# A change to a kernel

A Trainium2 kernel in Tile. Each change is traced through the code before it is run; then its result is given, and at the end why.

## The inputs

From the reference program:

~~~python
D_MODEL = 1024
BATCH = 1
SEQ = 512
DEPTH = 1
GRID_W = 64
CTX_LEN = 256
EPS = 1e-6
MLSTM_HEADS = 4
MLSTM_DH = 128
MLSTM_W = MLSTM_HEADS * MLSTM_DH
MLSTM_GATES = 2 * 2 * MLSTM_HEADS
MLSTM_CHUNK = 128
ATTN_Q_HEADS = 8
ATTN_KV_HEADS = 2
ATTN_GROUP = ATTN_Q_HEADS // ATTN_KV_HEADS
ATTN_DH = 64
ATTN_Q_W = ATTN_Q_HEADS * ATTN_DH
ATTN_KV_W = ATTN_KV_HEADS * ATTN_DH
WINDOW = 128
ATTN_BLOCK = 128
ROPE_BASE = 10000.0
ROPE_AXIS_FREQS = ATTN_DH // 4
N_BRANCH = 2
IN_SIZES = (MLSTM_W, MLSTM_W, MLSTM_W, MLSTM_W, MLSTM_GATES,
            ATTN_Q_W, ATTN_KV_W, ATTN_KV_W, N_BRANCH * D_MODEL)
D_IN = 4 * MLSTM_W + MLSTM_GATES + ATTN_Q_W + 2 * ATTN_KV_W + N_BRANCH * D_MODEL
PEER_HEADS = 8
PEER_N_KEYS = 128
PEER_N_EXPERTS = PEER_N_KEYS * PEER_N_KEYS
PEER_KEY_DIM = 256
PEER_HALF = PEER_KEY_DIM // 2
PEER_TOPK = 16
PEER_BLOCK = 128
kernel_name = 'hybrid_mlstm_swa_peer_dit_block'
_drawn_inputs = setup_inputs
def setup_inputs(seed: int = 0) -> dict:
    key = jax.random.key(seed)
    ks = jax.random.split(key, 24)
    f32 = jnp.float32
    def nrm(k, shape, s):
        return jax.random.normal(k, shape, f32) * s
    gate_base = jnp.tile(jnp.concatenate([jnp.zeros((MLSTM_HEADS,), f32),
                                          jnp.linspace(3.0, 6.0, MLSTM_HEADS, dtype=f32)]), 2)
    return {
        'x': nrm(ks[0], (BATCH, SEQ, D_MODEL), 1.0),
        'c': nrm(ks[1], (BATCH, D_MODEL), 1.0),
        'ctx': nrm(ks[2], (BATCH, CTX_LEN, D_MODEL), 1.0),
        'c_ctx': nrm(ks[3], (D_MODEL,), 1.0),
        'w_ada': nrm(ks[4], (DEPTH, D_MODEL, 6 * D_MODEL), D_MODEL ** -0.5),
        'b_ada': nrm(ks[5], (DEPTH, 6 * D_MODEL), 0.02),
        'norm_mix_g': 1.0 + nrm(ks[6], (DEPTH, D_MODEL), 0.02),
        'norm_ffn_g': 1.0 + nrm(ks[7], (DEPTH, D_MODEL), 0.02),
        'w_in': nrm(ks[8], (DEPTH, D_MODEL, D_IN), D_MODEL ** -0.5),
        'b_mgates': gate_base + nrm(ks[9], (DEPTH, MLSTM_GATES), 0.1),
        'mlstm_norm_g': 1.0 + nrm(ks[10], (DEPTH, MLSTM_W), 0.02),
        'attn_q_norm_g': 1.0 + nrm(ks[11], (DEPTH, ATTN_DH), 0.02),
        'attn_k_norm_g': 1.0 + nrm(ks[12], (DEPTH, ATTN_DH), 0.02),
        'attn_sink': nrm(ks[13], (DEPTH, ATTN_Q_HEADS), 0.5),
        'w_branch_m': nrm(ks[14], (DEPTH, MLSTM_W, D_MODEL), MLSTM_W ** -0.5),
        'w_branch_a': nrm(ks[15], (DEPTH, ATTN_Q_W, D_MODEL), ATTN_Q_W ** -0.5),
        'w_out': nrm(ks[16], (DEPTH, D_MODEL, D_MODEL), D_MODEL ** -0.5),
        'peer_w_query': nrm(ks[17], (DEPTH, D_MODEL, PEER_HEADS * PEER_KEY_DIM), D_MODEL ** -0.5),
        'peer_sub_keys': nrm(ks[18], (DEPTH, PEER_HEADS, 2, PEER_N_KEYS, PEER_HALF), PEER_HALF ** -0.5),
        'peer_u': nrm(ks[19], (DEPTH, PEER_N_EXPERTS, D_MODEL), D_MODEL ** -0.5),
        'peer_v': nrm(ks[20], (DEPTH, PEER_N_EXPERTS, D_MODEL), 0.5),
    }
def setup_inputs(seed=0):
    import zlib
    import numpy as np
    out = dict(_drawn_inputs(seed))
    spreads = {}
    factors = {'mlstm_norm_g': 11.234,
     'attn_q_norm_g': 8.0,
     'attn_k_norm_g': 8.0,
     'attn_sink': 8.0,
     'norm_ffn_g': 4.604}
    for name, (base, spread) in spreads.items():
        noise = np.random.default_rng([zlib.crc32(name.encode()), seed]).standard_normal(out[name].shape)
        drawn = base * np.exp(spread * noise) if base else spread * noise
        out[name] = __import__('jax').numpy.asarray(drawn.astype(out[name].dtype))
    for name, factor in factors.items():
        out[name] = (out[name] * factor).astype(out[name].dtype)
    return out
~~~

## The kernel

This version passes the check below. Parts that the changes do not touch are left out, as marked.

~~~python
import math
from contextlib import ExitStack
import numpy as np
import concourse.bass as bass
import concourse.tile as tile
from concourse import mybir
import concourse._compat as _compat
def _warn_once_fixed(msg, *args, **kwargs):
    kwargs.pop("level", None)
_compat.warn_once_per_call_stack = _warn_once_fixed
_compat.log.warn_once_per_call_stack = _warn_once_fixed
try:
# ... lines 13 to 16 left out
F32 = mybir.dt.float32
F32R = mybir.dt.float32r
F16 = mybir.dt.float16
I32 = mybir.dt.int32
U32 = mybir.dt.uint32
AF = mybir.ActivationFunctionType
ALU = mybir.AluOpType
AX = mybir.AxisListType
PSUM = bass.MemoryType.PSUM
T, TC, D = 512, 256, 1024
NB, NCB = 4, 2
EPS = 1e-6
NEG = -1e30
# ... lines 30 to 36 stand in the diff
    def dump(name, t):
        if dbg is not None and name in dbg:
            nc.sync.dma_start(dbg[name], t)
    def dump2(name, pr):
        if dbg is not None and name in dbg:
            for i in range(2):
                a = pr.t[i]
                nc.sync.dma_start(dbg[name][:, 4 * i:4 * i + 4], a if a.dtype == F32 else a.bitcast(F32))
    cst = ctx.enter_context(tc.tile_pool(name="cst", bufs=1))
    def load_const(name, shape):
        t = cst.tile(shape, F32, name="c_" + name)
        nc.sync.dma_start(t, A[name])
        return t
    def split(hi, lo, src):
        S.activation(hi, src, AF.Copy)
        V.tensor_tensor(out=lo, in0=src, in1=hi.bitcast(F32), op=ALU.subtract)
    gen = ctx.enter_context(tc.tile_pool(name="gen", bufs=GEN))
    wk = ctx.enter_context(tc.tile_pool(name="wk", bufs=2))
    wp = ctx.enter_context(tc.tile_pool(name="wp", bufs=3))
    dr = ctx.enter_context(tc.tile_pool(name="dr", bufs=1, space=bass.MemoryType.DRAM))
    ps1 = ctx.enter_context(tc.tile_pool(name="ps1", bufs=6, space=PSUM))
    ps2 = ctx.enter_context(tc.tile_pool(name="ps2", bufs=1, space=PSUM))
    def ga(shape, dt, name):
        return gen.tile(shape, dt, name=name, tag="A")
    def wb(shape, dt, name):
        return wk.tile(shape, dt, name=name, tag="B", bufs=WKB)
    def pst(shape, name="ps"):
        return ps1.tile(shape, F32, name=name, tag="ps")
    class Pair:
        def __init__(self, dt, n, name):
            self.t = [ga([128, 4, n], dt, name + str(i)) for i in range(2)]
        def __getitem__(self, i):
            k = i[1]
            return self.t[k // 4][(i[0], k % 4) + tuple(i[2:])]
    mod = cst.tile([128, 48], F32, name="mod")
    modc = cst.tile([128, 16], F32, name="modc")
    ident = load_const("ident", [128, 128])
    ones = cst.tile([128, 128], F32, name="ones")
# ... lines 75 to 81 stand in the diff
        S.activation(sig, silp[i], AF.Sigmoid)
        V.tensor_tensor(out=silp[i], in0=silp[i], in1=sig, op=ALU.mult)
    xT = Pair(F32, T, "xT")
    for i in range(2):
        nc.sync.dma_start(xT.t[i], A["xT"][:, 4 * i:4 * i + 4])
    xcT = ga([128, 8, TC], F32, "xcT")
    nc.sync.dma_start(xcT, A["ctxT"])
    b_ada = load_const("b_ada", [128, 48])
    g_mix = load_const("g_mix", [128, 8])
    g_ffn = load_const("g_ffn", [128, 8])
# ... lines 92 to 102 stand in the diff
        ada(j)
    V.tensor_tensor(out=mod[:, :16], in0=mod[:, :16], in1=b_ada[:, :16], op=ALU.add)
    V.tensor_tensor(out=modc, in0=modc, in1=b_ada[:, :16], op=ALU.add)
    def scale_gain(name, sc, g):
        a = cst.tile([128, 8], F32, name=name)
        V.scalar_tensor_tensor(out=a, in0=sc, scalar=1.0, in1=g, op0=ALU.add, op1=ALU.mult)
        return a
    a1 = scale_gain("a1", mod[:, 8:16], g_mix)
    ac1 = scale_gain("ac1", modc[:, 8:16], g_mix)
    def rms_rows(src, n):
        p = pst([128, n])
        for k in range(8):
            sq = wb([128, n], F32, "sq")
            G.tensor_tensor(out=sq, in0=src[:, k], in1=src[:, k], op=ALU.mult)
            PE.matmul(p, ones, sq, start=(k == 0), stop=(k == 7))
        r = wb([128, n], F32, "rr")
        S.activation(r, p, AF.Sqrt, bias=epsc, scale=1.0 / D)
        rr = wb([128, n], F32, "rr")
        V.reciprocal(out=rr, in_=r)
        return rr
    def modulate(src, r, a, sh, hi, lo, n, hook=None):
        for k in range(8):
            t = wb([128, n], F32, "t")
            V.tensor_tensor(out=t, in0=src[:, k], in1=r, op=ALU.mult)
            h = wb([128, n], F32, "hm")
            V.tensor_scalar(h, t, a[:, k:k + 1], sh[:, k:k + 1], op0=ALU.mult, op1=ALU.add)
            split(hi[:, k], lo[:, k], h)
# ... lines 130 to 134 left out
    hchi, hclo = ga([128, 8, TC], F32R, "hchi"), ga([128, 8, TC], F32R, "hclo")
# ... lines 136 to 139 left out
    def wtiles(src, col, n):
        for kt in range(4):
            raw = wp.tile([128, 2, n], F32, name="wraw", tag="wraw", bufs=WR)
            nc.sync.dma_start(raw, src[kt * 256:(kt + 1) * 256, col:col + n].rearrange("(a p) n -> p a n", p=128))
            whi = wp.tile([128, 2, n], F32R, name="whi", tag="whi", bufs=WH)
            wlo = wp.tile([128, 2, n], F32R, name="wlo", tag="wlo", bufs=WH)
            split(whi, wlo, raw)
            yield kt, whi, wlo
    def mm3(p, sh, sl, mh, ml, first, last):
        PE.matmul(p, sh, mh, start=first, stop=False)
        PE.matmul(p, sl, mh, start=False, stop=False)
        PE.matmul(p, sh, ml, start=False, stop=last)
# ... lines 152 to 154 left out
        for kt, whi, wlo in wtiles(A["w_in"], col, n):
# ... lines 156 to 170 left out
    _, px = project(cX, 272, [], range(6))
    gk = cst.tile([128, 6, 16], F32, name="gk")
    bg = load_const("b_mgates", [128, 16])
    akv = ga([128, 6, 256], F32, "akv")
    for b in range(6):
        S.activation(akv[:, b], px[b][:, :256], AF.Copy)
        V.tensor_tensor(out=gk[:, b], in0=px[b][:, 256:272], in1=bg, op=ALU.add)
    kT = ga([128, NH, T], F32, "kT")
    ktok = ga([128, NB, NH, DH], F32, "ktok")
    kvc_ = ga([128, 2056], F32, "kvc")
    kvc = kvc_[:, 0:1024].rearrange("p (b n) -> p b n", b=NCB)
    vL = ga([128, NB, NH, 129], F32, "vL")
    vC = kvc_[:, 1024:2056].rearrange("p (b h n) -> p b h n", b=NCB, h=NH)
    pf, pt = project(cK, 512, range(4), (4, 5))
    for h in range(4):
        S.activation(kT[:, h], pf[h], AF.Copy, scale=KSCALE)
    for b in (4, 5):
        V.tensor_scalar(kvc[:, b - 4], pt[b], KSCALE, None, op0=ALU.mult)
    _, pt = project(cV, 512, [], range(6))
    V.memset(vL[:, :, :, 128:129], 1.0)
    V.memset(vC[:, :, :, 128:129], 1.0)
    for b in range(6):
        dst = vL[:, b] if b < 4 else vC[:, b - 4]
        src = pt[b].rearrange("p (h d) -> p h d", h=4)
        if b % 2:
            V.tensor_copy(dst[:, :, 0:128], src)
        else:
            S.activation(dst[:, :, 0:128], src, AF.Copy)
    for b in range(4):
        p = pst([128, 4, 128])
        for h in range(4):
            PE.transpose(p[:, h], kT[:, h, b * 128:b * 128 + 128], ident)
        V.tensor_copy(ktok[:, b], p)
# ... lines 204 to 210 stand in the diff
    V.memset(zz, 0.0)
    gv = gk.rearrange("p b (d k h) -> p b d k h", d=2, k=2)
    sg = wk.tile([128, 6, 2, 4], F32, name="sg", bufs=1)
    sg2 = wk.tile([128, 6, 2, 4], F32, name="sg2", bufs=1)
    for d in range(2):
        S.activation(sg[:, :, d], gv[:, :, d, 1], AF.Abs)
        V.tensor_copy(zz[:, :, d, 0, d * 4:d * 4 + 4], gv[:, :, d, 0])
    S.activation(sg, sg, AF.Exp, scale=-1.0)
    S.activation(sg, sg, AF.Ln, bias=1.0)
    for d in range(2):
        V.tensor_scalar(sg2[:, :, d], gv[:, :, d, 1], 0.0, None, op0=ALU.min)
        V.tensor_tensor(out=zz[:, :, d, 1, d * 4:d * 4 + 4], in0=sg2[:, :, d], in1=sg[:, :, d], op=ALU.subtract)
    rowt = ga([8, 2, 768], F32, "rowt")
    rowt2 = ga([8, 2, 768], F32, "rowt2")
    for kind in range(2):
        r = rowt[:, kind]
        for c0, c1 in ((0, 4), (4, 6)):
            p = pst([8, (c1 - c0) * 128])
            for c in range(c0, c1):
                o = p[:, (c - c0) * 128:(c - c0 + 1) * 128]
                PE.matmul(o, zz[:, fwd_order[c], 0, kind], ident, start=True, stop=False)
                PE.matmul(o, zz[:, bwd_order[c], 1, kind], rev, start=False, stop=True)
# ... lines 233 to 235 left out
    zrow = cst.tile([8, 128], F32, name="zrow")
    V.memset(zrow, 0.0)
    for c in range(6):
        s = slice(c * 128, c * 128 + 128)
        V.tensor_tensor_scan(out=cb[:, s], data0=lf[:, s], data1=zrow, initial=0.0, op0=ALU.add, op1=ALU.add)
    RR = ga([128, 768], F32, "RR")
    V.memset(RR, 0.0)
    ee, nM, il, wl = (RR[32 * i:32 * i + 8] for i in range(4))
    er = li
    V.tensor_tensor(out=er, in0=li, in1=cb, op=ALU.subtract)
    V.tensor_copy(ee, er)
    ms = cst.tile([8, 8], F32, name="ms")
    V.memset(ms[:, 0:1], 0.0)
    for c in range(6):
        s = slice(c * 128, c * 128 + 128)
        last = slice(c * 128 + 127, c * 128 + 128)
        V.tensor_tensor_scan(out=Mx[:, s], data0=er[:, s], data1=er[:, s], initial=ms[:, c:c + 1],
                             op0=ALU.max, op1=ALU.max)
        V.tensor_tensor(out=ms[:, c + 1:c + 2], in0=Mx[:, last], in1=cb[:, last], op=ALU.add)
# ... lines 255 to 262 stand in the diff
        PE.matmul(p[:, c], RR[:, c * 128:c * 128 + 128], selT, start=True, stop=True)
    V.tensor_copy(cpos, p)
    dec = cst.tile([128, 6, 2, 4], F32, name="dec")
    p = pst([128, 6, 32])
    PE.matmul(p, lastp, cpos, start=True, stop=True)
    S.activation(dec, p.rearrange("p c (d q h) -> p c d q h", d=2, q=4)[:, :, :, 2], AF.Exp)
    ct = cst.tile([128, 6, 2, 4, 4], F32, name="ct")
    cposv = cpos.rearrange("p c (d q h) -> p c d q h", d=2, q=4)
    V.tensor_copy(ct[:, 4:6, 0], cposv[:, 0:2, 0])
    V.tensor_copy(ct[:, 0:4, 0], cposv[:, 2:6, 0])
    p = pst([128, 6, 16])
    PE.matmul(p, rev, cpos[:, :, 16:32], start=True, stop=True)
    pv = p.rearrange("p c (q h) -> p c q h", q=4)
    for c in range(6):
        V.tensor_copy(ct[:, bwd_order[c], 1], pv[:, c])
    wgt = cst.tile([128, 6, 2, 4], F32, name="wgt")
    inter = cst.tile([128, 4, 2, 4], F32, name="inter")
    enm = cst.tile([128, 4, 2, 4], F32, name="enm")
    S.activation(wgt, ct[:, :, :, 3], AF.Exp)
    S.activation(inter, ct[:, 0:4, :, 2], AF.Exp)
    for d in range(2):
        V.tensor_tensor(out=enm[:, :, d], in0=ct[:, 0:4, d, 0], in1=ct[:, 0:4, d, 1], op=ALU.add)
        V.tensor_tensor(out=enm[:, :, d], in0=enm[:, :, d], in1=gv[:, 0:4, d, 0], op=ALU.subtract)
# ... lines 286 to 296 stand in the diff
    for h in range(4):
        pS = pst([128, 4, 128])
        for c in range(4):
            s = slice(c * 128, c * 128 + 128)
            PE.matmul(pS[:, c], kT[:, h, s], qT[:, h, s], start=True, stop=True)
        for d in range(2):
            pD = pst([128, 4, 128])
            for c in range(4):
                PE.matmul(pD[:, c], ct[:, c, d, 1, h:h + 1].to_broadcast([128, 128]), ident, start=True, stop=True)
            dm = wb([128, 4, 128], F32, "dm")
            V.tensor_tensor(out=dm, in0=pD, in1=mmask[:, d:d + 1].to_broadcast([128, 4, 128]), op=ALU.add)
            for c in range(4):
                S.activation(dm[:, c], dm[:, c], AF.Exp, bias=ct[:, c, d, 0, h:h + 1])
            V.tensor_tensor(out=dm, in0=pS, in1=dm, op=ALU.mult)
            order = (fwd_order, bwd_order)[d]
            Cst = None
            for i, b in enumerate(order):
                vv = vL[:, b, h] if b < 4 else vC[:, b - 4, h]
                if b < 4:
                    pN = pst([128, 2, 256])
                    s = slice(b * 128, b * 128 + 128)
                    PE.matmul(pN[:, 0, 0:129], dm[:, b], vv, start=True, stop=True)
                    PE.matmul(pN[:, 1, 0:129], qT[:, h, s], Cst, start=True, stop=True)
                    S.activation(num[d][:, b, h], pN[:, 1, 0:129], AF.Copy, scale=inter[:, b, d, h:h + 1])
                    V.tensor_tensor(out=num[d][:, b, h], in0=pN[:, 0, 0:129], in1=num[d][:, b, h], op=ALU.add)
# ... lines 322 to 324 left out
                kw = wk.tile([128, 128], F32, name="kw", tag="kw", bufs=3)
                G.tensor_scalar(kw, kk, wgt[:, b, d, h:h + 1], None, op0=ALU.mult)
                pC = pst([128, 129])
                PE.matmul(pC, kw, vv, start=True, stop=True)
                Cn = wk.tile([128, 129], F32, name="Cst", tag="Cst", bufs=3)
# ... lines 330 to 339 left out
        V.tensor_tensor(out=den[:, d], in0=den[:, d], in1=enm[:, :, d], op=ALU.max)
    V.reciprocal(out=rden, in_=den)
# ... lines 342 to 346 left out
    V.tensor_tensor(out=hs, in0=hs, in1=num[1][:, :, :, 0:128], op=ALU.add)
    sqv = num[1][:, :, :, 0:128]
    G.tensor_tensor(out=sqv, in0=hs, in1=hs, op=ALU.mult)
    ssq = wk.tile([128, 4, 4], F32, name="ssq", bufs=1)
    V.tensor_reduce(out=ssq, in_=sqv, op=ALU.add, axis=AX.X)
    S.activation(ssq, ssq, AF.Sqrt, bias=epsc, scale=1.0 / DH)
    rs = wk.tile([128, 4, 4], F32, name="rs", bufs=1)
    V.reciprocal(out=rs, in_=ssq)
    V.tensor_tensor(out=hs, in0=hs, in1=rs[:, :, :, None].to_broadcast([128, 4, 4, 128]), op=ALU.mult)
    dump("hs", hs)
    pf, _ = project(cO, 512, range(4), [])
# ... lines 358 to 367 left out
        V.scalar_tensor_tensor(out=mt, in0=p, scalar=g_m[:, h:h + 1], in1=sigo[:, h], op0=ALU.mult, op1=ALU.mult)
# ... lines 369 to 381 left out
    _, pq = project(cAQ, 512, [], range(4))
    pk = ps2.tile([128, 768], F32, name="pS2")
# ... lines 384 to 394 left out
        V.tensor_reduce(out=rq[:, 0, h0:10], in_=sq[:, h0:10], op=ALU.add, axis=AX.X)
        S.activation(rq[:, 0, h0:10], rq[:, 0, h0:10], AF.Sqrt, bias=epsc, scale=1.0 / 64)
        V.reciprocal(out=rq[:, 1, h0:10], in_=rq[:, 0, h0:10])
        V.tensor_tensor(out=tt, in0=tt, in1=rq[:, 1, h0:10, None].to_broadcast([128, nh, 64]), op=ALU.mult)
        V.tensor_tensor(out=tt, in0=tt, in1=gain.rearrange("p (h d) -> p h d", h=10)[:, h0:10], op=ALU.mult)
# ... lines 400 to 419 left out
    for g in range(2):
# ... lines 421 to 423 left out
        for o in (a, z):
            V.tensor_tensor(out=kst[g][o, 1], in0=pk[a], in1=kst[g][a, 0].bitcast(F32), op=ALU.subtract)
    ahi, alo = ga([128, NB, 4, 128], F32R, "ahi"), ga([128, NB, 4, 128], F32R, "alo")
    for n in range(4):
        lat = [b for b in (n - 1, n, n + 1) if 0 <= b < 4]
        kb = [4, 5] + lat
        nk = len(kb)
        nl = len(lat) * 128
        po = pst([128, 4, 128])
        Pp = {}
        mx = wk.tile([128, 4, 8], F32, name="mx", tag="mx")
        for h in range(8):
            g, j = h // 4, h % 4
            ps = ps2.tile([128, 1024], F32, name="pS2")
            q = qst[g][:, n, j]
            for c in range(2):
                kk = kst[g][:, c]
                PE.matmul(ps[:, 256:512], q, kk[:, 512:768], start=(c == 0), stop=(c == 1))
                PE.matmul(ps[:, 512:512 + nl], q, kk[:, lat[0] * 128:lat[0] * 128 + nl], start=(c == 0), stop=(c == 1))
            sm = wb([128, 640], F32, "sm")
            so, si, mk = sm[:, 0:nk * 128], ps[:, 256:256 + nk * 128], amask[:, 0:nk * 128]
            if n == 0:
                so, si = (x.rearrange("p (a b) -> p a b", a=2) for x in (so, si))
                mk = amask[:, 0:640].rearrange("p (a b) -> p a b", b=128)
                mk = bass.AP(tensor=mk.tensor, offset=mk.offset, ap=[list(mk.ap[0]), [384, 2], [1, 256]])
            V.tensor_tensor_reduce(out=so, in0=si, in1=mk, scale=1.0, scalar=sink[:, h:h + 1],
                                   op0=ALU.add, op1=ALU.max, accum_out=mx[:, 0, h:h + 1])
            V.tensor_scalar(mx[:, 1, h:h + 1], mx[:, 0, h:h + 1], -1.0, None, op0=ALU.mult)
            S.activation(sm[:, 0:nk * 128], sm[:, 0:nk * 128], AF.Exp, bias=mx[:, 1, h:h + 1],
                         accum_out=mx[:, 2, h:h + 1])
            Pp[h] = sm
        V.tensor_tensor(out=mx[:, 3], in0=sink, in1=mx[:, 0], op=ALU.subtract)
        S.activation(mx[:, 3], mx[:, 3], AF.Exp)
# ... lines 457 to 463 stand in the diff
                pp = pst([128, 4, 128])
                for j in range(4):
                    PE.transpose(pp[:, j], Pp[4 * g + j][:, i * 128:i * 128 + 128], ident)
                pt_ = wb([128, 4, 128], F32, "pTs")
                if (i + g) % 2:
                    V.tensor_copy(pt_, pp)
                else:
                    S.activation(pt_, pp, AF.Copy)
                pts.append(pt_)
            for g in range(2):
                PE.matmul(po[64 * g:64 * g + 64], akv[:, blk, 128 + 64 * g:192 + 64 * g], pts[g],
# ... lines 475 to 483 stand in the diff
        sgs = []
        for br in range(2):
            gm = wp.tile([128, 8, 128], F32, name="wraw", tag="wraw", bufs=WR)
            col = cG + br * 1024 + n * 128
            nc.sync.dma_start(gm, A["w_in"][:, col:col + 128].rearrange("(a p) n -> p a n", p=128))
            whi = wp.tile([128, 8, 128], F32R, name="whi", tag="whi", bufs=WH)
            wlo = wp.tile([128, 8, 128], F32R, name="wlo", tag="wlo", bufs=WH)
            split(whi, wlo, gm)
            p = pst([128, T])
            for k in range(8):
                mm3(p, whi[:, k], wlo[:, k], hhi[:, k], hlo[:, k], k == 0, k == 7)
            s_ = wb([128, T], F32, "sgm")
            S.activation(s_, p, AF.Sigmoid)
            sgs.append(s_)
        wbr = wp.tile([128, 2, 4, 128], F32, name="wraw", tag="wraw", bufs=WR)
        for br, nm in ((0, "w_bm"), (1, "w_ba")):
            nc.sync.dma_start(wbr[:, br], A[nm][:, n * 128:n * 128 + 128].rearrange("(a p) n -> p a n", p=128))
        whi = wp.tile([128, 2, 4, 128], F32R, name="whi", tag="whi", bufs=WH)
        wlo = wp.tile([128, 2, 4, 128], F32R, name="wlo", tag="wlo", bufs=WH)
        split(whi, wlo, wbr)
        pz = []
        for br, (ah, al) in enumerate(((mhi, mlo), (ahi, alo))):
            p = pst([128, T])
            for k in range(4):
# ... lines 508 to 511 left out
                mm3(p, whi[:, br, k], wlo[:, br, k], mh, ml, k == 0, k == 3)
            pz.append(p)
        z0 = wb([128, T], F32, "sgm")
        V.tensor_tensor(out=sgs[0], in0=pz[0], in1=sgs[0], op=ALU.mult)
        V.tensor_tensor(out=sgs[1], in0=pz[1], in1=sgs[1], op=ALU.mult)
        G.tensor_tensor(out=z0, in0=sgs[0], in1=sgs[1], op=ALU.add)
        split(zh[n // 4][:, n % 4], zl[n // 4][:, n % 4], z0)
    g1 = mod[:, 16:24]
    x1T = Pair(F32, T, "x1T")
    for n in range(8):
        wo = wp.tile([128, 8, 128], F32, name="wraw", tag="wraw", bufs=WR)
        nc.sync.dma_start(wo, A["w_out"][:, n * 128:n * 128 + 128].rearrange("(a p) n -> p a n", p=128))
        whi = wp.tile([128, 8, 128], F32R, name="whi", tag="whi", bufs=WH)
        wlo = wp.tile([128, 8, 128], F32R, name="wlo", tag="wlo", bufs=WH)
        split(whi, wlo, wo)
        p = pst([128, T])
        for k in range(8):
            mm3(p, whi[:, k], wlo[:, k], zh[k // 4][:, k % 4], zl[k // 4][:, k % 4], k == 0, k == 7)
        xr = wb([128, T], F32, "xr")
        nc.sync.dma_start(xr, A["xT"][:, n])
        V.scalar_tensor_tensor(out=x1T[:, n], in0=p, scalar=g1[:, n:n + 1], in1=xr, op0=ALU.mult, op1=ALU.add)
    dump2("x1T", x1T)
    a2 = scale_gain("a2", mod[:, 32:40], g_ffn)
    rl = rms_rows(x1T, T)
    h2hi, h2lo = Pair(F32R, T, "h2hi"), Pair(F32R, T, "h2lo")
    TS = SB * 128
    TD = T - TS
    if SB:
        tokh = ga([128, 2, D], F32, "tokh")
    def to_tok(k, h):
        if SB:
            p = pst([128, 128])
            PE.transpose(p, h[:, 0:128], ident)
            V.tensor_copy(tokh[:, 0, k * 128:k * 128 + 128], p)
# ... lines 546 to 552 stand in the diff
            p = pst([128, 4, 128])
            for k in range(4):
# ... lines 555 to 567 stand in the diff
        sk = wk.tile([128, 128], F32, name="sk", tag="sk")
        nc.sync.dma_start(sk, A["subkT"][hp])
        whi = wp.tile([128, 8, 128], F32R, name="whi", tag="whi", bufs=WH)
        wlo = wp.tile([128, 8, 128], F32R, name="wlo", tag="wlo", bufs=WH)
        split(whi, wlo, wq)
        p = pst([128, T])
        for k in range(8):
            mm3(p, whi[:, k], wlo[:, k], h2hi[:, k], h2lo[:, k], k == 0, k == 7)
        qs = wb([128, T], F32, "qs")
        S.activation(qs, p, AF.Copy)
        p = pst([128, 4, 128])
        for b in range(4):
# ... lines 580 to 640 stand in the diff
            if b == 0:
                dump("pick", pk_)
        return
    gtiles = {}
    def gather(src, idx, s):
        if s % 2 == 0:
            gtiles[0] = ga([128, 2, D], F32, "gath")
        t = gtiles[0][:, s % 2]
        G.indirect_dma_start(out=t, out_offset=None, in_=src,
                             in_offset=bass.IndirectOffsetOnAxis(ap=idx[:, s:s + 1], axis=0))
        return t
    if SB:
        pick = choose(0)
        fi = wb([128, 2, 128], F32, "fi")
        idx = wk.tile([128, 2, 128], I32, name="idx", bufs=1)
        V.scalar_tensor_tensor(out=fi[:, 0], in0=pick[:, 0], scalar=128.0, in1=pick[:, 1], op0=ALU.mult, op1=ALU.add)
        V.scalar_tensor_tensor(out=fi[:, 1], in0=pick[:, 1], scalar=128.0, in1=pick[:, 0], op0=ALU.mult, op1=ALU.add)
        V.tensor_copy(idx, fi)
        gw = wk.tile([128, 2, 128], F32, name="gw", bufs=1)
        V.tensor_copy(gw[:, 1], pick[:, 2])
        urows = A["u"]
        vrows = A["v"].rearrange("a b d -> (a b) d")
        for s in range(128):
            t = gather(urows, idx[:, 0], s)
            V.tensor_tensor_reduce(out=t, in0=t, in1=tokh[:, 0], scale=1.0, scalar=0.0,
                                   op0=ALU.mult, op1=ALU.add, accum_out=gw[:, 0, s:s + 1])
        S.activation(gw[:, 0], gw[:, 0], AF.Gelu_apprx_tanh)
        V.tensor_tensor(out=gw[:, 0], in0=gw[:, 0], in1=gw[:, 1], op=ALU.mult)
        for s in range(128):
            t = gather(vrows, idx[:, 1], s)
            if s == 0:
                V.tensor_scalar(tokh[:, 1], t, gw[:, 0, 0:1], None, op0=ALU.mult)
            else:
# ... lines 674 to 710 stand in the diff
                                 AF.Copy, scale=1.0 / 16384.0)
# ... lines 712 to 749 stand in the diff
        for b in range(4 - SB):
# ... lines 751 to 757 stand in the diff
            src = tokh[:, 1, d_] if b < SB else accs[b - SB][c]
            y = wb([128, 512], F32, "y")
            V.tensor_tensor(out=y, in0=src, in1=g2r[:, d_], op=ALU.mult)
            xr = wb([128, 512], F32, "xr")
            nc.sync.dma_start(xr, x1d[:, b, d_])
            V.tensor_tensor(out=y, in0=y, in1=xr, op=ALU.add)
            nc.sync.dma_start(out[b * 128:b * 128 + 128, d_], y)
def rope_tables():
    rows = T // 64
    row = np.repeat(np.arange(rows), 64).astype(np.float32)
    col = np.tile(np.arange(64), rows).astype(np.float32)
    inv = (np.float32(10000.0) ** (-np.arange(16, dtype=np.float32) / np.float32(16))).astype(np.float32)
    ang = np.concatenate([row[:, None] * inv, col[:, None] * inv], axis=-1).astype(np.float32)
    t = np.stack([np.cos(ang), np.sin(ang)], 1).astype(np.float32)
    return np.ascontiguousarray(t.reshape(4, 128, 2, 32).transpose(1, 0, 2, 3))
# ... lines 773 to 800 stand in the diff
    ct = np.ascontiguousarray
    f = {}
    f["xT"] = ct(a["x"][0].T.reshape(8, 128, T).transpose(1, 0, 2))
    f["ctxT"] = ct(a["ctx"][0].T.reshape(8, 128, TC).transpose(1, 0, 2))
    f["c"] = a["c"].reshape(1, D)
    f["c_ctx"] = a["c_ctx"].reshape(1, D)
    f["w_adaT"] = ct(a["w_ada"][0].T.reshape(48, 128, D))
    col = lambda v, n: ct(v.reshape(n, 128).T)
    f["b_ada"] = col(a["b_ada"][0], 48)
    f["g_mix"] = col(a["norm_mix_g"][0], 8)
    f["g_ffn"] = col(a["norm_ffn_g"][0], 8)
    f["g_mlstm"] = col(a["mlstm_norm_g"][0], 4)
    w = a["w_in"][0]
    hp = np.arange(512).reshape(2, 4, 64).transpose(1, 0, 2).reshape(-1)
    f["w_in"] = np.concatenate([w[:, 0:2048], w[:, 2064:2576][:, hp], w[:, 2576:2832], w[:, 2048:2064], w[:, 2832:]], axis=1)
    f["b_mgates"] = np.tile(a["b_mgates"][0], (128, 1))
    f["qkgain"] = np.tile(np.concatenate([np.tile(a["attn_q_norm_g"][0], 8), np.tile(a["attn_k_norm_g"][0], 2)]), (128, 1))
    f["sink"] = np.tile(a["attn_sink"][0], (128, 1))
    f["w_bm"] = a["w_branch_m"][0]
    f["w_ba"] = ct(a["w_branch_a"][0][hp])
    f["w_out"] = a["w_out"][0]
    f["w_q"] = a["peer_w_query"][0]
    f["subkT"] = ct(a["peer_sub_keys"][0].reshape(16, 128, 128).transpose(0, 2, 1))
    f["uT"] = ct(a["peer_u"][0].reshape(128, 128, 8, 128).transpose(1, 3, 2, 0))
    f["u"] = a["peer_u"][0]
    f["v"] = ct(a["peer_v"][0].reshape(128, 128, D).transpose(1, 0, 2))
    f.update(constants())
    return f
def kernel(**inputs):
# ... lines 830 to 833 left out
    A = {}
    for k, v in arrays.items():
        A[k[3:]] = nc.dram_tensor(k, v.shape, mybir.dt.from_np(v.dtype), kind="ExternalInput").ap()
# ... lines 837 to 842 left out
~~~

## The check

Each version is built for the chip and then run in the instruction-level simulator with its race detector on. The run must end, and the outputs must be finite and agree with the reference within bounds. A version can fail by a data race, a semaphore race, a deadlock, NaN or inf, wrong values, a read of memory that it has not written, or a refusal by the build. The simulator fills memory that was never written with NaN and refuses most reads of bytes that still belong to an earlier tile. Tile gives a tile its slot at its first write; tiles of one tag take their slots in the order in which the code first writes them, while other ready work may be reordered; a deadlock over slots is found when the kernel is built.

## Change 1, to the kernel above

~~~diff
--- before.py
+++ after.py
@@ -30,7 +30,8 @@
 KSCALE = 128.0 ** -0.5
 NH, DH = 4, 128
 SB = 1
-GEN, WKB, WR, WH = 14, 12, 4, 3
+N1 = 48
+GEN, WKB, WR, WH = 15, 12, 4, 3
 def body(ctx, tc, A, out, dbg=None, peer=True):
     nc = tc.nc
     V, S, G, PE = nc.vector, nc.scalar, nc.gpsimd, nc.tensor
@@ -75,7 +76,7 @@
     V.memset(ones, 1.0)
     epsc = cst.tile([128, 1], F32, name="epsc")
     V.memset(epsc, EPS)
-    silp = [wk.tile([128, D], F32, name="sil", bufs=1), ga([128, D], F32, "silc")]
+    silp = [ga([128, D], F32, "sil"), ga([128, D], F32, "silc")]
     for i, nm in enumerate(("c", "c_ctx")):
         nc.sync.dma_start(silp[i], A[nm].to_broadcast([128, D]))
         sig = ga([128, D], F32, "sig")
@@ -92,11 +93,11 @@
     def ada(j):
         w = wp.tile([128, D], F32, name="wraw", tag="wraw", bufs=WR)
         nc.sync.dma_start(w, A["w_adaT"][j])
-        junk = wk.tile([128, D], mybir.dt.bfloat16, name="junk", bufs=1)
+        junk = wb([128, D], mybir.dt.bfloat16, "junk")
         V.tensor_tensor_reduce(out=junk, in0=w, in1=silp[0], scale=1.0, scalar=0.0,
                                op0=ALU.mult, op1=ALU.add, accum_out=mod[:, j:j + 1])
         if j < 16:
-            junk2 = wk.tile([128, D], mybir.dt.bfloat16, name="junk", bufs=1)
+            junk2 = wb([128, D], mybir.dt.bfloat16, "junk")
             V.tensor_tensor_reduce(out=junk2, in0=w, in1=silp[1], scale=1.0, scalar=0.0,
                                    op0=ALU.mult, op1=ALU.add, accum_out=modc[:, j:j + 1])
     for j in range(16):
@@ -204,7 +205,9 @@
     dump("gk", gk)
     dump("vL", vL)
     dump("ktok", ktok)
-    rev = load_const("rev", [128, 128])
+    pc = ga([128, 128 + 128 + 256 + 32], F32, "pc")
+    nc.sync.dma_start(pc, A["pc"])
+    rev, lastp, mmask, selT = pc[:, 0:128], pc[:, 128:256], pc[:, 256:512].rearrange("p (d t) -> p d t", d=2), pc[:, 512:544]
     fwd_order = [4, 5, 0, 1, 2, 3]
     bwd_order = [5, 4, 3, 2, 1, 0]
     zz = wk.tile([128, 6, 2, 2, 8], F32, name="zz", bufs=1)
@@ -255,8 +258,6 @@
         V.tensor_scalar(il[:, s], Mx[:, s], -1.0, ms[:, c:c + 1], op0=ALU.mult, op1=ALU.add)
         V.tensor_scalar(wl[:, s], er[:, s], Mx[:, last], None, op0=ALU.subtract)
     V.tensor_scalar(nM, Mx, -1.0, None, op0=ALU.mult)
-    selT = load_const("sel", [128, 32])
-    lastp = load_const("lastp", [128, 128])
     cpos = wk.tile([128, 6, 32], F32, name="cpos", bufs=1)
     p = pst([128, 6, 32])
     for c in range(6):
@@ -286,11 +287,13 @@
     S.activation(enm, enm, AF.Exp)
     dump("enm", enm)
     dump("ct", ct)
+    for j in range(16, 48):
+        ada(j)
+    V.tensor_tensor(out=mod[:, 16:48], in0=mod[:, 16:48], in1=b_ada[:, 16:48], op=ALU.add)
     qT = ga([128, NH, T], F32, "qT")
     pf, _ = project(cQ, 512, range(4), [])
     for h in range(4):
         S.activation(qT[:, h], pf[h], AF.Copy)
-    mmask = load_const("mmask", [128, 2, 128])
     num = {}
     for d in range(2):
         num[d] = ga([128, NB, NH, 129], F32, "num%d" % d)
@@ -457,7 +460,7 @@
         V.tensor_tensor(out=mx[:, 2], in0=mx[:, 2], in1=mx[:, 3], op=ALU.add)
         V.reciprocal(out=mx[:, 0], in_=mx[:, 2])
         for h in range(8):
-            G.tensor_scalar(Pp[h][:, 0:nk * 128], Pp[h][:, 0:nk * 128], mx[:, 0, h:h + 1], None, op0=ALU.mult)
+            V.tensor_scalar(Pp[h][:, 0:nk * 128], Pp[h][:, 0:nk * 128], mx[:, 0, h:h + 1], None, op0=ALU.mult)
         for i, blk in enumerate(kb):
             pts = []
             for g in range(2):
@@ -475,9 +478,6 @@
                           start=(i == 0), stop=(i == nk - 1))
         split(ahi[:, n], alo[:, n], po)
     dump("ahi", ahi.bitcast(F32))
-    for j in range(16, 48):
-        ada(j)
-    V.tensor_tensor(out=mod[:, 16:48], in0=mod[:, 16:48], in1=b_ada[:, 16:48], op=ALU.add)
     zh = [ga([128, 4, T], F32R, "zhi%d" % i) for i in range(2)]
     zl = [ga([128, 4, T], F32R, "zlo%d" % i) for i in range(2)]
     for n in range(8):
@@ -546,7 +546,6 @@
     modulate(x1T, rl, a2, mod[:, 24:32], h2hi, h2lo, T, hook=to_tok)
     dump2("h2hi", h2hi)
     x1d = dr.tile([128, 4, D], F32, name="x1d")
-    g2r = ga([128, D], F32, "g2r")
     for b in range(4):
         xt = wp.tile([128, D], F32, name="wraw", tag="wraw", bufs=WR)
         for c in range(2):
@@ -555,13 +554,56 @@
                 PE.transpose(p[:, k], x1T[:, 4 * c + k, b * 128:b * 128 + 128], ident)
             V.tensor_copy(xt[:, c * 512:c * 512 + 512], p)
         nc.sync.dma_start(x1d[:, b], xt)
-    for c in range(2):
-        p = pst([128, 4, 128])
-        for k in range(4):
-            PE.matmul(p[:, k], mod[:, 40 + 4 * c + k:41 + 4 * c + k].to_broadcast([128, 128]), ident,
-                      start=True, stop=True)
-        V.tensor_copy(g2r[:, c * 512:c * 512 + 512], p)
+    iota16 = cst.tile([128, 16, 16], F16, name="iota16")
+    nc.sync.dma_start(iota16, A["iota16"])
+    iota = cst.tile([128, 128, 4], F16, name="iota")
+    nc.sync.dma_start(iota, A["iota"])
+    def top16(src, val, ids):
+        V.max(out=val[:, 0:8], in_=src)
+        V.max_index(ids[:, 0:8], val[:, 0:8], src)
+        V.match_replace(out=src, in_to_replace=val[:, 0:8], in_values=src, imm_value=-3e38)
+        V.max(out=val[:, 8:16], in_=src)
+        V.max_index(ids[:, 8:16], val[:, 8:16], src)
+    def choose(b):
+        vals, ids = cands[b]
+        idf = wb([128, 16, 16], F16, "idf")
+        V.tensor_copy(idf, ids)
+        cand = sc[b].rearrange("p (h c) n -> p h (c n)", h=8)
+        vv = vals.rearrange("p (h c) k -> p h c k", c=2)
+        G.tensor_tensor(out=cand.rearrange("p h (a b) -> p h a b", a=16),
+                        in0=vv[:, :, 0, :, None].to_broadcast([128, 8, 16, 16]),
+                        in1=vv[:, :, 1, None, :].to_broadcast([128, 8, 16, 16]), op=ALU.add)
+        top = wb([128, 8, 16], F32, "top")
+        pos = wb([128, 8, 16], U32, "pos")
+        for h in range(8):
+            top16(cand[:, h], top[:, h], pos[:, h])
+        ab = wb([128, 2, 128], U32, "ab")
+        pf_ = pos.rearrange("p h k -> p (h k)")
+        V.tensor_scalar(ab[:, 0], pf_, 4, None, op0=ALU.logical_shift_right)
+        V.tensor_scalar(ab[:, 1], pf_, 15, None, op0=ALU.bitwise_and)
+        abf = wb([128, 2, 8, 16], F16, "abf")
+        V.tensor_copy(abf.rearrange("p c h k -> p c (h k)"), ab)
+        pick = wb([128, 3, 128], F32, "pick")
+        idv = idf.rearrange("p (h c) k -> p h c k", c=2)
+        ohs = sc[b].rearrange("p h n -> p (h n)").bitcast(F16).rearrange("p (c h a k) -> p c h a k", c=2, h=8, a=16)
+        for c in range(2):
+            oh = ohs[:, c]
+            V.tensor_tensor(out=oh, in0=iota16[:, None].to_broadcast([128, 8, 16, 16]),
+                            in1=abf[:, c, :, None, :].to_broadcast([128, 8, 16, 16]), op=ALU.is_equal)
+            G.tensor_tensor(out=oh, in0=oh, in1=idv[:, :, c, :, None].to_broadcast([128, 8, 16, 16]), op=ALU.mult)
+            V.tensor_reduce(out=pick[:, c].rearrange("p (h k) -> p h k", h=8), in_=oh.rearrange("p h a k -> p h k a"),
+                            op=ALU.add, axis=AX.X)
+        sm = wk.tile([128, 2, 8], F32, name="psm", tag="psm", bufs=1)
+        ex = wb([128, 8, 16], F32, "ex")
+        V.tensor_tensor(out=ex, in0=top, in1=top[:, :, 0:1].to_broadcast([128, 8, 16]), op=ALU.subtract)
+        S.activation(ex, ex, AF.Exp)
+        V.tensor_reduce(out=sm[:, 0], in_=ex, op=ALU.add, axis=AX.X)
+        V.reciprocal(out=sm[:, 1], in_=sm[:, 0])
+        V.tensor_tensor(out=pick[:, 2].rearrange("p (h k) -> p h k", h=8), in0=ex,
+                        in1=sm[:, 1, :, None].to_broadcast([128, 8, 16]), op=ALU.mult)
+        return pick
     sc = [ga([128, 16, 128], F32, "sc%d" % b) for b in range(4)]
+    cands = [(wb([128, 16, 16], F32, "vals"), wb([128, 16, 16], U32, "ids")) for b in range(4)]
     for hp in range(16):
         wq = wp.tile([128, 8, 128], F32, name="wraw", tag="wraw", bufs=WR)
         nc.sync.dma_start(wq, A["w_q"][:, hp * 128:hp * 128 + 128].rearrange("(a p) n -> p a n", p=128))
@@ -580,61 +622,8 @@
             PE.matmul(p[:, b], qs[:, b * 128:b * 128 + 128], sk, start=True, stop=True)
         for b in range(4):
             S.activation(sc[b][:, hp], p[:, b], AF.Copy)
+            top16(sc[b][:, hp], cands[b][0][:, hp], cands[b][1][:, hp])
     dump("sc0", sc[0])
-    iota16 = load_const("iota16", [128, 16])
-    iota = cst.tile([128, 128], F16, name="iota")
-    iof = load_const("iota128", [128, 128])
-    V.tensor_copy(iota, iof)
-    def choose(b):
-        vals = wb([128, 16, 16], F32, "vals")
-        ids = wb([128, 16, 16], U32, "ids")
-        for hp in range(16):
-            s_ = sc[b][:, hp]
-            V.max(out=vals[:, hp, 0:8], in_=s_)
-            V.max_index(ids[:, hp, 0:8], vals[:, hp, 0:8], s_)
-            V.match_replace(out=s_, in_to_replace=vals[:, hp, 0:8], in_values=s_, imm_value=-3e38)
-            V.max(out=vals[:, hp, 8:16], in_=s_)
-            V.max_index(ids[:, hp, 8:16], vals[:, hp, 8:16], s_)
-        idf = wb([128, 16, 16], F32, "idf")
-        V.tensor_copy(idf, ids)
-        cand = sc[b].rearrange("p (h c) n -> p h (c n)", h=8)
-        vv = vals.rearrange("p (h c) k -> p h c k", c=2)
-        G.tensor_tensor(out=cand.rearrange("p h (a b) -> p h a b", a=16),
-                        in0=vv[:, :, 0, :, None].to_broadcast([128, 8, 16, 16]),
-                        in1=vv[:, :, 1, None, :].to_broadcast([128, 8, 16, 16]), op=ALU.add)
-        top = wb([128, 8, 16], F32, "top")
-        pos = wb([128, 8, 16], U32, "pos")
-        for h in range(8):
-            s_ = cand[:, h]
-            V.max(out=top[:, h, 0:8], in_=s_)
-            V.max_index(pos[:, h, 0:8], top[:, h, 0:8], s_)
-            V.match_replace(out=s_, in_to_replace=top[:, h, 0:8], in_values=s_, imm_value=-3e38)
-            V.max(out=top[:, h, 8:16], in_=s_)
-            V.max_index(pos[:, h, 8:16], top[:, h, 8:16], s_)
-        ab = wb([128, 2, 128], U32, "ab")
-        pf_ = pos.rearrange("p h k -> p (h k)")
-        V.tensor_scalar(ab[:, 0], pf_, 4, None, op0=ALU.logical_shift_right)
-        V.tensor_scalar(ab[:, 1], pf_, 15, None, op0=ALU.bitwise_and)
-        abf = wb([128, 2, 128], F32, "abf")
-        V.tensor_copy(abf, ab)
-        pick = wb([128, 3, 128], F32, "pick")
-        idv = idf.rearrange("p (h c) k -> p h c k", c=2)
-        for c in range(2):
-            oh = sc[b].rearrange("p h n -> p (h n)").rearrange("p (q a) -> p q a", a=16)
-            V.tensor_tensor(out=oh, in0=iota16[:, None, :].to_broadcast([128, 128, 16]),
-                            in1=abf[:, c, :, None].to_broadcast([128, 128, 16]), op=ALU.is_equal)
-            oh4 = oh.rearrange("p (h k) a -> p h k a", h=8)
-            G.tensor_tensor(out=oh4, in0=oh4, in1=idv[:, :, c, None, :].to_broadcast([128, 8, 16, 16]), op=ALU.mult)
-            V.tensor_reduce(out=pick[:, c], in_=oh, op=ALU.add, axis=AX.X)
-        sm = wk.tile([128, 2, 8], F32, name="psm", tag="psm", bufs=1)
-        ex = wb([128, 8, 16], F32, "ex")
-        V.tensor_tensor(out=ex, in0=top, in1=top[:, :, 0:1].to_broadcast([128, 8, 16]), op=ALU.subtract)
-        S.activation(ex, ex, AF.Exp)
-        V.tensor_reduce(out=sm[:, 0], in_=ex, op=ALU.add, axis=AX.X)
-        V.reciprocal(out=sm[:, 1], in_=sm[:, 0])
-        V.tensor_tensor(out=pick[:, 2].rearrange("p (h k) -> p h k", h=8), in0=ex,
-                        in1=sm[:, 1, :, None].to_broadcast([128, 8, 16]), op=ALU.mult)
-        return pick
     if not peer:
         for b in range(4):
             pk_ = choose(b)
@@ -674,37 +663,37 @@
                 V.scalar_tensor_tensor(out=tokh[:, 1], in0=t, scalar=gw[:, 0, s:s + 1], in1=tokh[:, 1],
                                        op0=ALU.mult, op1=ALU.add)
     NGR, GS = 32, 4
-    ohp = ctx.enter_context(tc.tile_pool(name="ohp", bufs=3))
     Gd = dr.tile([NGR, 128, TD, GS], F32, name="Gd")
-    pT = ga([128, 4, 128 * (4 - SB)], F32, "pT")
+    pT16 = ga([128, 4, 128 * (4 - SB)], F16, "pT16")
     for b in range(SB, 4):
         pick = choose(b)
         p = pst([128, 3, 128])
         for c in range(3):
             PE.transpose(p[:, c], pick[:, c], ident)
         s_ = slice((b - SB) * 128, (b - SB) * 128 + 128)
-        V.tensor_copy(pT[:, 0:2, s_], p[:, 0:2])
+        S.activation(pT16[:, 0:2, s_], p[:, 0:2], AF.Copy)
         gs = wk.tile([128, 128], F32, name="gs", tag="gs", bufs=1)
         S.activation(gs, p[:, 2], AF.Copy, scale=16384.0)
-        g16 = wk.tile([128, 128], F16, name="g16", tag="g16", bufs=1)
-        V.tensor_copy(g16, gs)
-        V.tensor_copy(pT[:, 2, s_], g16)
-        V.tensor_tensor(out=pT[:, 3, s_], in0=gs, in1=pT[:, 2, s_], op=ALU.subtract)
+        V.tensor_copy(pT16[:, 2, s_], gs)
+        V.tensor_tensor(out=pT16[:, 3, s_], in0=gs, in1=pT16[:, 2, s_], op=ALU.subtract)
         for tg in range(4):
             stg = [ga([128, 16, 32, GS], F32, "stg%d" % i) for i in range(2)]
             t0 = (b - SB) * 128 + tg * 32
             for tp in range(4):
                 p = ps2.tile([128, 8, 128], F32, name="pS2")
+                ts_ = t0 + tp * 8
+                bc = lambda c: pT16[:, c, ts_:ts_ + 8].rearrange("p (u t) -> p u t", u=2)[:, :, None, :].to_broadcast([128, 2, 128, 4])
+                io = iota[:, None].to_broadcast([128, 2, 128, 4])
+                oa = wb([128, 2, 128, 4], F16, "oa")
+                ob = [wb([128, 2, 128, 4], F16, "ob%d" % i) for i in range(3)]
+                V.tensor_tensor(out=oa, in0=io, in1=bc(0), op=ALU.is_equal)
+                V.tensor_tensor(out=ob[0], in0=io, in1=bc(1), op=ALU.is_equal)
+                for c in range(2):
+                    V.tensor_tensor(out=ob[1 + c], in0=ob[0], in1=bc(2 + c), op=ALU.mult)
                 for ti in range(8):
-                    t = t0 + tp * 8 + ti
-                    oa = ohp.tile([128, 128], F16, name="oa")
-                    ob = ohp.tile([128, 2, 128], F16, name="ob")
-                    V.tensor_scalar(oa, iota, pT[:, 0, t:t + 1], None, op0=ALU.is_equal)
                     for c in range(2):
-                        V.tensor_scalar(ob[:, c], iota, pT[:, 1, t:t + 1], pT[:, 2 + c, t:t + 1],
-                                        op0=ALU.is_equal, op1=ALU.mult)
-                    PE.matmul(p[:, ti], oa, ob[:, 0], start=True, stop=False)
-                    PE.matmul(p[:, ti], oa, ob[:, 1], start=False, stop=True)
+                        PE.matmul(p[:, ti], oa[:, ti // 4, :, ti % 4], ob[1 + c][:, ti // 4, :, ti % 4],
+                                  start=(c == 0), stop=(c == 1))
                 for i in range(2):
                     S.activation(stg[i][:, :, tp * 8:tp * 8 + 8],
                                  p[:, :, i * 64:i * 64 + 64].rearrange("p t (g i) -> p g t i", g=16),
@@ -712,38 +701,30 @@
             for i in range(2):
                 nc.sync.dma_start(Gd[i * 16:i * 16 + 16, :, t0:t0 + 32].rearrange("g p t i -> p g (t i)"),
                                   stg[i].rearrange("p g t i -> p g (t i)"))
-    Sd = dr.tile([NGR, 128, GS, TD], F32, name="Sd")
-    for i2 in range(128):
-        if i2 % GS == 0:
-            St = ga([128, GS, TD], F32, "St")
-        ur = wp.tile([128, 8, 128], F32, name="wraw", tag="wraw", bufs=WR)
-        nc.sync.dma_start(ur, A["uT"][i2])
-        uh = wp.tile([128, 8, 128], F32R, name="whi", tag="whi", bufs=WH)
-        ul = wp.tile([128, 8, 128], F32R, name="wlo", tag="wlo", bufs=WH)
-        S.activation(uh, ur, AF.Copy)
-        (V if i2 % 3 == 0 else G).tensor_tensor(out=ul, in0=ur, in1=uh.bitcast(F32), op=ALU.subtract)
-        p = pst([128, TD])
+    Sd = dr.tile([N1 // GS, 128, GS, TD], F32, name="Sd")
+    state = {}
+    def halves(src, i2):
+        raw = wp.tile([128, 1024], F32, name="wraw", tag="wraw", bufs=WR)
+        nc.sync.dma_start(raw, src)
+        hi = wp.tile([128, 1024], F32R, name="whi", tag="whi", bufs=WH)
+        lo = wp.tile([128, 1024], F32R, name="wlo", tag="wlo", bufs=WH)
+        S.activation(hi, raw, AF.Copy)
+        (V if i2 % 3 == 0 else G).tensor_tensor(out=lo, in0=raw, in1=hi.bitcast(F32), op=ALU.subtract)
+        return hi, lo
+    def u_part(i2, p, dst):
+        uh, ul = halves(A["uT"][i2].rearrange("p k n -> p (k n)"), i2)
         for k in range(8):
-            mm3(p, uh[:, k], ul[:, k], h2hi[:, k, TS:], h2lo[:, k, TS:], k == 0, k == 7)
-        S.activation(St[:, i2 % GS], p, AF.Gelu_apprx_tanh)
-        if i2 % GS == GS - 1:
-            nc.scalar.dma_start(Sd[i2 // GS], St)
-    accs = [[pst([128, 512], "acc") for _ in range(2)] for _ in range(4 - SB)]
-    for i2 in range(128):
+            s_ = slice(k * 128, k * 128 + 128)
+            mm3(p, uh[:, s_], ul[:, s_], h2hi[:, k, TS:], h2lo[:, k, TS:], k == 0, k == 7)
+        S.activation(dst, p, AF.Gelu_apprx_tanh)
+    def v_part(i2, act):
         gi = i2 % GS
         if gi == 0:
-            Gt = ga([128, TD, GS], F32, "Gt")
-            nc.sync.dma_start(Gt, Gd[i2 // GS])
-            St = ga([128, GS, TD], F32, "St")
-            nc.sync.dma_start(St, Sd[i2 // GS])
-        vr = wp.tile([128, 1024], F32, name="wraw", tag="wraw", bufs=WR)
-        nc.sync.dma_start(vr, A["v"][i2])
-        vh = wp.tile([128, 1024], F32R, name="whi", tag="whi", bufs=WH)
-        vl = wp.tile([128, 1024], F32R, name="wlo", tag="wlo", bufs=WH)
-        S.activation(vh, vr, AF.Copy)
-        (V if i2 % 3 == 0 else G).tensor_tensor(out=vl, in0=vr, in1=vh.bitcast(F32), op=ALU.subtract)
+            state["G"] = ga([128, TD, GS], F32, "Gt")
+            nc.sync.dma_start(state["G"], Gd[i2 // GS])
+        vh, vl = halves(A["v"][i2], i2 + 1)
         w = wb([128, TD], F32, "w")
-        V.tensor_tensor(out=w, in0=St[:, gi], in1=Gt[:, :, gi], op=ALU.mult)
+        V.tensor_tensor(out=w, in0=act, in1=state["G"][:, :, gi], op=ALU.mult)
         wh = wb([128, TD], F32R, "wh")
         wl_ = wb([128, TD], F32R, "wl")
         split(wh, wl_, w)
@@ -751,7 +732,32 @@
             s_ = slice(b * 128, b * 128 + 128)
             for c in range(2):
                 d_ = slice(c * 512, c * 512 + 512)
-                mm3(accs[b][c], wh[:, s_], wl_[:, s_], vh[:, d_], vl[:, d_], i2 == 0, i2 == 127)
+                mm3(accs[b][c], wh[:, s_], wl_[:, s_], vh[:, d_], vl[:, d_], i2 == N1 % 128, i2 == (N1 - 1) % 128)
+    for i2 in range(N1):
+        if i2 % GS == 0:
+            St = ga([128, GS, TD], F32, "St")
+        u_part(i2, pst([128, TD]), St[:, i2 % GS])
+        if i2 % GS == GS - 1:
+            nc.scalar.dma_start(Sd[i2 // GS], St)
+    accs = [[pst([128, 512], "acc") for _ in range(2)] for _ in range(4 - SB)]
+    for i2 in range(N1, 128):
+        if i2 % 2 == 0:
+            p2 = ps2.tile([128, 2, 512], F32, name="pS2")
+        a_ = wb([128, TD], F32, "act")
+        u_part(i2, p2[:, i2 % 2, :TD], a_)
+        v_part(i2, a_)
+    for i2 in range(N1):
+        if i2 % GS == 0:
+            St = ga([128, GS, TD], F32, "St")
+            nc.sync.dma_start(St, Sd[i2 // GS])
+        v_part(i2, St[:, i2 % GS])
+    g2r = ga([128, D], F32, "g2r")
+    for c in range(2):
+        p = ps2.tile([128, 4, 128], F32, name="pS2")
+        for k in range(4):
+            PE.matmul(p[:, k], mod[:, 40 + 4 * c + k:41 + 4 * c + k].to_broadcast([128, 128]), ident,
+                      start=True, stop=True)
+        V.tensor_copy(g2r[:, c * 512:c * 512 + 512], p)
     for b in range(4):
         for c in range(2):
             d_ = slice(c * 512, c * 512 + 512)
@@ -773,28 +779,25 @@
 def constants():
     c = {}
     c["ident"] = np.eye(128, dtype=np.float32)
-    c["rev"] = np.ascontiguousarray(np.eye(128, dtype=np.float32)[::-1])
     sel = np.zeros((128, 32), np.float32)
     for d in range(2):
         for q in range(4):
             for h in range(4):
                 sel[q * 32 + d * 4 + h, d * 16 + q * 4 + h] = 1
-    c["sel"] = sel
     lastp = np.zeros((128, 128), np.float32)
     lastp[127] = 1
-    c["lastp"] = lastp
     i = np.arange(128)
     mm = np.zeros((128, 2, 128), np.float32)
     mm[:, 0][i[:, None] > i[None, :]] = NEG
     mm[:, 1][i[:, None] < i[None, :]] = NEG
-    c["mmask"] = mm
+    c["pc"] = np.concatenate([np.eye(128, dtype=np.float32)[::-1], lastp, mm.reshape(128, 256), sel], axis=1)
     am = np.zeros((128, 640), np.float32)
     am[:, 256:384][i[None, :] < i[:, None]] = NEG
     am[:, 512:640][i[None, :] > i[:, None]] = NEG
     c["amask"] = am
     c["rope"] = rope_tables()
-    c["iota16"] = np.tile(np.arange(16, dtype=np.float32), (128, 1))
-    c["iota128"] = np.tile(np.arange(128, dtype=np.float32), (128, 1))
+    c["iota16"] = np.tile(np.repeat(np.arange(16, dtype=np.float16), 16).reshape(16, 16), (128, 1, 1))
+    c["iota"] = np.tile(np.repeat(np.arange(128, dtype=np.float16), 4).reshape(128, 4), (128, 1, 1))
     return c
 def layout(inputs):
     a = {k: np.asarray(v) for k, v in inputs.items()}
~~~

### Trace

1. Hunks in order.
- Constants: `N1 = 48`, GEN 14 to 15 (tag "A").
- `silp[0]` moves to tag A; `junk` and `junk2` move to tag B (12 slots).
- `rev`, `lastp`, `mmask`, `selT` become views of one A tile `pc` [128,544]; their loads go.
- `ada(16..47)` moves ahead of `qT`.
- The attention scaling moves from G to V.
- `g2r` moves to the end and uses `ps2`.
- F16 `iota16` and `iota` arrive by DMA; `top16` is new; `choose` is rewritten; `cands` takes eight B tiles; `top16` runs inside the `hp` loop.
- `ohp` goes; `pT16` is F16; `oa` and `ob` are B tiles, eight tokens per trip.
- The expert loops split at N1; `Sd` shrinks; start and stop flags change.
- `constants()` follows.

2. SBUF per partition. An A slot is sized by `num`, 4·4·129·4 = 8256 B; it may be padded by a little. GEN adds one slot, +8256. New `cst` tiles add `iota16` 512 and `iota` 1024. Removed: `sil` 4096, `junk` 2048, `rev` 512, `lastp` 512, `sel` 128, `mmask` 1024, old `iota16` 64, old `iota` 256, `iof` 512, `ohp` 3·(256+512) = 2304, `g16` 256, in sum 11712. Net 9792 − 11712 = −1920 B. The B slot stays at `sm`, 2560 B; `oa` is 2·128·4·2 = 2048 and `junk` 2048. Space shrinks.

3. `pc` offsets: 128+128+256+32 = 544, concatenated as reversed eye, `lastp`, `mm`, `sel`, matching the four slices. The DMA precedes the first read of `rev`.

4. Moved `ada`. It reads `silp[0]`, written at the start; `mod[:, 16:24]` is first read at `g1`, after. Does tag A overflow while `sil` is held? Live at `num`: hhi/hlo up to 4 (allocation left out), akv, kT, ktok, kvc_, vL, pc, qT, num0, num1 = 13, plus `sil` until ada(47) = 14. At `RR`: 4, akv, kT, ktok, kvc_, vL, pc, sil, rowt, rowt2, RR = 14, plus hchi and hclo, whose last reader is probably `project(cV…)`, earlier. Lines left out may add tiles; the printed count stays within 15.

5. Tag B in the `hp` loop. `cands` are first written at hp=0 by `top16`, in order b=0..3, after `qs`(0). Eight slots are then held; `qs` cycles in the other four, each freed after its four matmuls. hp=15 ends with eight held and four free.

6. `choose(0)`: `idf` 9, `top` 10, `pos` 11, `ab` 12. `ids`(0) is freed after `V.tensor_copy(idf, ids)` and `vals`(0) after the `G.tensor_tensor` into `cand`; both precede. So `abf` and `pick` take those two slots. `pos` frees after `ab`, `ab` after `abf`; `ex` and `fi` take them. At most 12, every wait points backwards. `choose(1)`: four cands of b=2,3 remain plus at most seven new = 11. In the `tp` loop for b=1: four cands, `oa` and three `ob` = 8. No cycle in B.

7. Does moving `top16` change values? `S.activation(sc[b][:, hp], …)` writes, then `top16` reads and replaces in place, the same five instructions per slice. PSUM `p` is read only by S.

8. New `choose` indexing. `sc[b]` is 8192 B = 4096 F16 = c2·h8·a16·k16. `iota16[p,a,k] = a`. `abf[:, c, h, k]` is broadcast along a; `idv[:, h, c, a]` along k. The reduce over `p h k a` sums over a, giving `ids[h,c,ab[h,k]]`. Values up to 127 are exact in F16. `ohs` overwrites `cand` after the last `max_index` read of it, both on V and tracked on the same tile. The G multiply has F16 operands, all in SBUF, three free dims. The reduce output `pick` is F32.

9. `pT16`. Rows 0:2 are integers from PSUM via S. Row 2 is F16(gs) with gs ≤ 16384, inside F16 range. Row 3 is `gs − pT16[:, 2]`, mixed F32/F16 inputs, rounded to F16. Before, `ob` was F16 as well, so the low part took the same rounding. The tile is [128,4,384]; b=1..3 fill 0:384, each before its `tg` loop.

10. One-hot trip. `ts_` for b=1, tg=0, tp=0 is 0; last is 256+96+24 = 376, reading 376:384. `bc(c)[p,u,n,t]` = token `ts_+4u+t`; `iota[p,n,t] = n`. `oa[:, ti // 4, :, ti % 4]` is token ti as [128,128] with step 4 elements, 8 B, start element-aligned for F16. Is a stepped stationary operand legal? The Trainium skill, TensorE page, gives a column-step range of −1,023 to 1,024 for fast weight load, so step 4 is inside it. Each `p[:, ti]` group (start, stop) closes before the next start in that bank.

11. Tag A late. Live: h2hi/h2lo 4, tokh, sc 4 = 9 after x1T ends; `gath`, `pT16`, two `stg`, `St` fit: after `choose(0)` sc0 frees, 8 + pT16 + 2 stg = 11. Later: 4 + tokh + Gt, St. `g2r` comes last, with room.

12. `ps1` slots. The first loop's 48 `pst` tiles and the three `choose` transposes are all first written before `accs` and freed by S. `accs` then take all 6 slots; nothing afterwards calls `pst`: `u_part` uses `p2`, and `g2r` uses `ps2`. Closed.

13. `ps2`, one slot of two banks. i2=48: `p2` allocated, `p2[:, 0, :384]` in the first bank, Gelu reads it; i2=49 writes `p2[:, 1, :384]`, the second bank, `first` at k=0. i2=50 waits for both Gelus, which need a B slot for `act`; `act`, `w`, `wh`, `wl` free after the accumulating matmuls issued earlier. i2=126,127 is the last pair. The last `stg` tiles of `ps2` are earlier in code order and need no `ps1`.

14. `wp` slots, WH=3. Per trip whi: u then v. u(48) frees after its matmuls; v(48) after matmuls that need only Gelu(48); u(49) takes the third slot; v(49) waits on u(48). All backwards, and PE order u48, v48, u49 agrees.

15. Flags and indices. Order of `v_part` is 48..127, then 0..47. Start at `i2 == 48`, stop at `i2 == 47`: first and last. Each acc owns a bank. 48 is a multiple of GS=4, so `state["G"]` loads `Gd[12]` at i2=48, `Gd[31]` at 124, `Gd[0]` at 0. `Sd` has 12 groups, written 0..11 and read 0..11; the Trainium skill, DMA Engines page, warns that the queue does not order such DMAs, and here the order comes from Tile's dependency on the DRAM tile `Sd`. `accs` is a closure name bound before the first `v_part` call. `uT[i2]` flattened as (k n) makes `uh[:, s_]` equal the old `uh[:, k]`.

16. Weighing. No slot cycle, index error or unwritten read follows from the printed lines, and space falls. Open risks: tag A in the mLSTM section, where allocations are left out, and a builder check on F16 outputs or stepped PE operands. The riskiest new access is `oa[:, ti // 4, :, ti % 4]`, closed by the matching `rearrange("p (u t) -> p u t", u=2)` and the `iota` layout. The forecast is a pass.

Verdict before the run: it passes the check (chance of passing: 66 in 100).

### Result

The version passed the check.

## Why change 1 passed

A near version deadlocked:

~~~text
DeadlockException: Deadlock detected!
Tile ps_16161 (needed by I-16162, InstMatmult from kernel.py::758) is waiting for a slot of tag 'ps' (without tag= or offset=, a tile's tag is its name) of pool 'ps1' (bufs=6); all of that tag's slots are held by acc_9626, acc_9627, acc_9628, acc_9629, acc_9630, acc_9631.
If the tiles on a line above must be live at the same time, raise bufs= for their tag or give some of them another tag.
  line 841, in kernel: with tile.TileContext(nc) as tc:
~~~

From that version to this one:

~~~diff
--- before.py
+++ after.py
@@ -754,5 +754,5 @@
     g2r = ga([128, D], F32, "g2r")
     for c in range(2):
-        p = pst([128, 4, 128])
+        p = ps2.tile([128, 4, 128], F32, name="pS2")
         for k in range(4):
             PE.matmul(p[:, k], mod[:, 40 + 4 * c + k:41 + 4 * c + k].to_broadcast([128, 128]), ident,
~~~

The weakest place is the `g2r` block, which the change moves from before the expert loops to after them. By then `accs = [[pst([128, 512], "acc") for _ in range(2)] for _ in range(4 - SB)]` holds 2·3 = 6 tiles of tag "ps", and `ps1` has `bufs=6`. Their last readers are the output loop's `V.tensor_tensor(out=y, in0=src, in1=g2r[:, d_], op=ALU.mult)`, which need `g2r`. The rule comes from the code and the message: a tile cannot get a slot when every holder is freed only by work that depends on that tile.

The line that keeps it right is `p = ps2.tile([128, 4, 128], F32, name="pS2")`. The single `ps2` slot was last held by `p2` of i2=126 and 127, freed after their Gelu reads, which do not need `g2r`.

The near version had `p = pst([128, 4, 128])` there. Its message says `ps_16161` waits for tag 'ps' of `ps1` while `acc_9626` to `acc_9631` hold all six slots: matmul needs a slot, the slot needs `y`, `y` needs `g2r`. Tile found this while building, so no program resulted. In the earlier passing kernel the same `pst` line stood before `accs` was allocated, and its copies freed the slots first. On the chip this version is not run.

The trace in hindsight. The forecast was right. Step 12 decided it: six `accs` fill `ps1`, and `g2r` uses `ps2`. Step 6 says "four cands of b=2,3 remain plus at most seven new = 11"; at the start of `choose(1)` the `vals` and `ids` of b=1 are also held, six in all, and with the seven new tiles the crude bound is 13. It fits because `ids`(1) frees after `idf` is written and `vals`(1) after the `cand` add. Step 13 speaks of "`stg` tiles of `ps2`", but `stg` comes from `ga` (tag A) and the `ps2` tiles of that loop are `p`; it also frees `act` and `w` after the accumulating matmuls, while their last readers are the multiply into `w` and `split(wh, wl_, w)`, which come earlier. Step 4 counted tag A with allocations left out. The pass settles that 15 slots of tag A suffice and that the build accepts F16 outputs and the step-4 stationary operand; it settles nothing about the chip.

To carry over. When a block that allocates a PSUM tile is moved past long-lived accumulators, count the tag's held slots at the new place and check whether the holders' last readers depend on the moved block's result.
